# A change to a kernel

A Trainium2 kernel in raw Bass. Each change is traced through the code before it is run; then its result is given, and at the end why.

## The inputs

From the reference program:

~~~python
D_MODEL = 1024
BATCH = 1
SEQ = 1024
DEPTH = 1
MEM_LEN = 256
EXPAND = 2
D_MIX = EXPAND * D_MODEL
GLA_HEADS = 4
GLA_HEAD_K = 128
GLA_HEAD_V = 256
GLA_KEY_WIDTH = GLA_HEADS * GLA_HEAD_K
GLA_VAL_WIDTH = GLA_HEADS * GLA_HEAD_V
GLA_LOWRANK = 16
GLA_GATE_TAU = 16.0
HGRN_HEADS = 4
HGRN_HEAD_DIM = 128
HGRN_WIDTH = HGRN_HEADS * HGRN_HEAD_DIM
LB_FLOOR = 1e-30
XATTN_HEADS = 4
XATTN_HEAD_DIM = 128
XATTN_WIDTH = XATTN_HEADS * XATTN_HEAD_DIM
SPLIT_SIZES = (GLA_KEY_WIDTH, GLA_KEY_WIDTH, GLA_VAL_WIDTH, GLA_LOWRANK,
               HGRN_WIDTH, HGRN_WIDTH, HGRN_WIDTH,
               XATTN_WIDTH,
               D_MIX)
D_IN_PROJ = 6160
CHUNK = 16
NORM_EPS = 1e-6
PLE_DIM = 256
CHUNK_2 = 128
A_GROUPS = 8
A_GROUP_DIM = D_MODEL // A_GROUPS
A_WIDTH = A_GROUPS * A_GROUP_DIM
B_HEADS = 8
B_QK_DIM = 64
B_V_DIM = 2 * B_QK_DIM
B_QK_WIDTH = B_HEADS * 2 * B_QK_DIM
B_WIDTH = B_HEADS * B_V_DIM
Q_BLOCK = 128
ROPE_THETA = 10000.0
LN_EPS = 1e-5
RMS_EPS = 1e-5
def setup_inputs(seed=0):
    out = dict(first_inputs(seed))
    for name, value in second_inputs(seed + 1).items():
        if name != "x":
            out[name + "_2"] = value
    return out
def setup_inputs(seed=0):
    import zlib
    import numpy as np
    out = dict(_drawn_inputs(seed))
    spreads = {}
    factors = {'gla_b_gate': 3.449,
     'a_ln_g_2': 35.718,
     'a_ln_b_2': 64.0,
     'a_b_s_2': 8.0,
     'b_lam_q1_2': 3.693,
     'b_lam_k1_2': 8.0,
     'b_lam_q2_2': 64.0,
     'b_lam_k2_2': 64.0,
     'b_subln_g_2': 8.0}
    for name, (base, spread) in spreads.items():
        noise = np.random.default_rng([zlib.crc32(name.encode()), seed]).standard_normal(out[name].shape)
        drawn = base * np.exp(spread * noise) if base else spread * noise
        out[name] = __import__('jax').numpy.asarray(drawn.astype(out[name].dtype))
    for name, factor in factors.items():
        out[name] = (out[name] * factor).astype(out[name].dtype)
    return out
~~~

## The kernel

This version passes the check below. Parts that the changes do not touch are left out, as marked.

~~~python
from contextlib import ExitStack
import concourse.bass as bass
import concourse.mybir as mybir
import numpy as np
F32 = mybir.dt.float32
F32R = mybir.dt.float32r
I32 = mybir.dt.int32
ACT = mybir.ActivationFunctionType
ALU = mybir.AluOpType
AX = mybir.AxisListType
P = 128
TOK = 1024
D = 1024
KT = D // P
NT = TOK // P
HALF = 512
CB = 256
# ... lines 18 to 29 left out
LAM_INIT = 0.2
ALPHA = 2.0 ** 0.25
NEG = -1e30
# ... lines 33 to 38 stand in the diff
ROWS2 = GB + D
VA, QH, KH, VH, PG = 0, D, 2 * D, 3 * D, 4 * D
NORM, MEMN, GLAB, HLB, GLAN, HGN, XAN, SUBG, E1, E2, ROOT = 0, 8, 16, 20, 24, 26, 27, 28, 29, 30, 31
def build(nc, I, out):
# ... lines 43 to 48 left out
    mixT = dram("mixT", [2 * D, TOK])
    x2_dram = dram("x2_dram", [TOK, D])
    feat2 = dram("feat2", [ROWS2, TOK])
    tok2 = dram("tok2", [TOK, 5 * D])
    ybT = dram("ybT", [D, TOK])
    prodA = dram("prodA", [D, TOK])
    prodB = dram("prodB", [D, TOK])
    ctx = ExitStack()
    with ctx:
        def sb(name, shape, dt=F32, where=ctx):
            return where.enter_context(nc.sbuf_tensor(name, shape, dt))
        def sem(name):
            return ctx.enter_context(nc.semaphore(name))
        ident = sb("ident", [P, P])
# ... lines 63 to 68 left out
        small = sb("small", [P, 64])
# ... lines 70 to 110 left out
        with ExitStack() as own:
            X = sb("X", [P, NT, D], F32, own)
            fill = sb("fill", [P, 2, TOK], F32, own)
            bc = sb("bc", [P, 2, D], F32, own)
            xj = sb("xj", [P, D], F32, own)
            with ExitStack() as part:
                fterm = sb("fill_terms", [P, 4, TOK], F32, part)
# ... lines 118 to 120 left out
        with ExitStack() as own:
            sv = sb("sm_v", [P, D], F32, own)
            svn = sb("sm_vn", [P, D], F32, own)
            su = sb("sm_u", [P, 8, P], F32, own)
            sz = sb("sm_z", [P, 8, P], F32, own)
# ... lines 126 to 131 left out
        with ExitStack() as own:
# ... lines 133 to 142 left out
            dg = sb("da_gate", [P, TOK], F32, own)
            dy = sb("da_y", [P, TOK], F32, own)
            don = sb("da_on", [P, 2, P], F32, own)
# ... lines 146 to 152 left out
            dlam = sb("da_lam", [P, 8], F32, own)
        def bank(n, count=1):
# ... lines 155 to 158 left out
        ps_6, ps_7 = bank(6)[:, 0, :], bank(7)[:, 0, :]
        ps_fill = [ps_a[:, 0, :], ps_a[:, 1, :], ps_b[:, 0, :], ps_b[:, 1, :]]
        credits = {}
        def credited(name, engine, credit):
            s = sem(name)
# ... lines 164 to 168 left out
        w_loaded = [sem("w_loaded0"), sem("w_loaded1")]
        w_high = sem("w_high")
        w_split = credited("w_split", "pool", 2)
        tile_done = credited("tile_done", "pe", 8)
        tile_out = credited("tile_out", "act", 2)
        stored = [credited(f"stored{n}", "act", 16) for n in range(SLOTS)]
        phase = sem("phase")
        fill_in = [sem("fill_in0"), sem("fill_in1")]
        fill_tp = sem("fill_tp")
        fill_hi = sem("fill_hi")
        fill_lo = sem("fill_lo")
        step = sem("step")
# ... lines 181 to 193 left out
        class Segment:
            g, u = 0, 0
            def __init__(self, n, form, func, dest, at, scale=1.0):
                self.n, self.form, self.func, self.dest, self.at, self.scale = n, form, func, dest, at, scale
                self.place(Segment.g, Segment.u, 2, 0)
                Segment.g += n
                Segment.u += n if func is not None else 0
                self.u_end = Segment.u
            def place(self, g, u, stride, it0):
                self.first, self.stride = g, stride
                self.g0, self.u0, self.at0 = g - it0 * stride, u - it0 * stride, self.at - it0 * 2 * CB
        def alternate(segs, it0):
            g, u = segs[0].first, segs[0].u0
            for n, s in enumerate(segs):
                s.place(g + 2 * n, u + 2 * n, 2 * len(segs), it0)
            return segs
        Segment.g = Segment.u = 0
        gemm1 = [
            Segment(2, "F", ACT.Copy, feat1, Q1, P ** -0.5),
            Segment(2, "F", ACT.Copy, feat1, K1),
            Segment(4, "F", ACT.Copy, feat1, HQ),
            Segment(4, "T", ACT.Copy, tok1, 0),
            Segment(2, "T", ACT.Copy, tok1, D),
            Segment(2, "F", ACT.Copy, feat1, XQ),
            Segment(8, "F", ACT.Silu, feat1, GATE),
        ]
        gemm_out = [[Segment(4, "T", None, None, 0)] for h in range(2)]
        gemm2 = [
# ... lines 222 to 236 stand in the diff
                sp.wait_ge(w_split, pair * 2 + (b + 1))
# ... lines 238 to 251 stand in the diff
            act.wait_ge(tile_done, it * (4 * s.stride) + (4 * (s.g0 + b) + 12))
            act.wait_ge(w_loaded[b], it * (8 * s.stride) + (s.g0 // 2 + 2) * 16)
            nc.scalar.activation(w_hi[b][:], w_raw[:, b, :, :], ACT.Copy).then_inc(w_high, 1)
        PARTS = 4
        def gemm_part(pe, s, it, b, i, part):
            if part == 0:
                if i == 0:
                    pe.wait_ge(w_split, it * s.stride + (s.g0 + b + 3))
                pe.wait_ge(tile_out, it * (4 * s.stride) + (4 * (s.g0 + b) + i + 1))
            if s.form == "F":
                f, h = i // 2, i % 2
                for k in range(part * KT // PARTS, (part + 1) * KT // PARTS):
                    wh, wl = [x[b][:, k, f * P:(f + 1) * P] for x in (w_hi, w_lo)]
                    ah, al = [x[:, k, h * HALF:(h + 1) * HALF] for x in (at_hi, at_lo)]
                    nc.tensor.matmul(ps_gemm[i % 2], wh, ah, start=(k == 0), stop=False)
                    nc.tensor.matmul(ps_gemm[i % 2], wh, al, start=False, stop=False)
                    last = nc.tensor.matmul(ps_gemm[i % 2], wl, ah, start=False, stop=(k == KT - 1))
            else:
                for n in range(part * 2 * KT // PARTS, (part + 1) * 2 * KT // PARTS):
                    j, k = n // KT, n % KT
                    t = 2 * i + j
                    o = ps_gemm[i % 2][:, j * CB:(j + 1) * CB]
                    wh, wl = [x[b][:, k, :] for x in (w_hi, w_lo)]
                    ah, al = [x[:, k, t * P:(t + 1) * P] for x in (at_hi, at_lo)]
                    nc.tensor.matmul(o, ah, wh, start=(k == 0), stop=False)
                    nc.tensor.matmul(o, ah, wl, start=False, stop=False)
                    last = nc.tensor.matmul(o, al, wh, start=False, stop=(k == KT - 1))
            if part == PARTS - 1:
                last.then_inc(tile_done, 1)
# ... lines 281 to 287 left out
        def evacuate(act, s, it, b, i):
            t = 4 * (s.g0 + b) + i
            act.wait_ge(tile_done, it * (4 * s.stride) + (t + 9))
            act.wait_ge(stored[i], it * (16 * s.stride) + (s.u0 + b + 1) * 16)
            nc.scalar.activation(stage[:, i, :], ps_gemm[i % 2], s.func, scale=s.scale).then_inc(tile_out, 1)
            if s.form == "F":
                row = it * (2 * CB) + (s.at0 + b * CB + (i // 2) * P)
                to = s.dest[bass.ds(row, P), (i % 2) * HALF:(i % 2 + 1) * HALF]
                of = stage[:, i, :]
            else:
                col = it * (2 * CB) + (s.at0 + b * CB)
                to = s.dest[2 * i * P:2 * (i + 1) * P, bass.ds(col, CB)].rearrange("(t p) n -> p t n", p=P)
                of = stage[:, i, :].rearrange("p (t n) -> p t n", t=2)
            act.wait_ge(tile_out, it * (4 * s.stride) + (t + 3))
            act.dma_start(to, of).then_inc(stored[i], 16)
        def gemm_act(act, segs):
            for s in segs:
                with act.Fori(0, s.n // 2) as it:
                    for b in range(2):
                        if s.func is not None:
                            for i in range(4):
# ... lines 309 to 322 stand in the diff
                    for b in range(2):
                        for i in range(4):
                            dve.wait_ge(tile_done, it * 8 + (4 * (s.g0 + b) + i + 9))
                            x = X[:, 2 * i:2 * i + 2, bass.ds(it * (2 * CB) + (s.at0 + b * CB), CB)]
                            nc.vector.tensor_tensor(x, ps_gemm[i % 2].rearrange("p (t n) -> p t n", t=2), x,
                                                    ALU.add).then_inc(tile_out, 1)
        def all_stored(eng, segs):
            for n in range(SLOTS):
                eng.wait_ge(stored[n], 16 * (segs[-1].u_end + 1))
        def all_products(eng, segs):
            eng.wait_ge(tile_done, 4 * (segs[-1].first + segs[-1].n) + 8)
        consts_in, mem_ld, ss_done, rs_done = (sem(n) for n in ("consts_in", "mem_ld", "ss_done", "rs_done"))
        x_ld = [sem(f"x_ld{t}") for t in range(NT)]
        memw_ld = [sem("memw_ld0"), sem("memw_ld1")]
        scaled, mem_tp, mem_ev, mem_prod, mem_out = (
            sem(n) for n in ("scaled", "mem_tp", "mem_ev", "mem_prod", "mem_out"))
        def p0_sp(sp):
            sp.dma_start(mem_in[:], I["mem"].rearrange("(t p) d -> p t d", p=P)).then_inc(mem_ld, 16)
            for to, of in ((ident, "ident"), (cols, "cols"), (causal, "causal"), (w_up, "w_up")):
# ... lines 342 to 353 left out
        def p0_act(act):
            junk = stage[:].rearrange("p (a b) n -> p a (b n)", a=2)
            for t in range(MT + NT):
# ... lines 357 to 359 left out
                nc.scalar.activation(junk[:, t % 2], mem_in[:, t, :] if t < MT else x0[:, t - MT, :], ACT.Square,
                                     scale=D ** -0.5, accum_out=small[:, t:t + 1]).then_inc(ss_done, 1)
# ... lines 362 to 370 left out
            for b in range(2):
                act.wait_ge(w_loaded[b], 16)
                nc.scalar.activation(w_hi[b][:], w_raw[:, b, :, :], ACT.Copy).then_inc(w_high, 1)
# ... lines 374 to 437 left out
        gl_ld, gl_high, gl_low, gl_prod, gl_out = (sem(n) for n in ("gl_ld", "gl_high", "gl_low", "gl_prod", "gl_out"))
        z_prod, z_in, g_act, g_dve, g_st, k_st = (sem(n) for n in ("z_prod", "z_in", "g_act", "g_dve", "g_st", "k_st"))
        hf_ld = sem("hf_ld")
        lb_act, lb_dve = sem("lb_act"), sem("lb_dve")
# ... lines 442 to 467 left out
        def p1_act(act):
            act.wait_ge(gl_ld, 16)
            nc.scalar.activation(gl_hi[:], gl_raw[:], ACT.Copy).then_inc(gl_high, 1)
            for h in range(2):
                act.wait_ge(gl_prod, h + 1)
                nc.scalar.activation(glrT[:, h * HALF:(h + 1) * HALF], ps_b[0:16, h, :], ACT.Copy).then_inc(gl_out, 1)
# ... lines 474 to 510 left out
        def p1_dve(dve):
# ... lines 512 to 531 left out
            for h in range(HEADS):
# ... lines 533 to 550 left out
                nc.vector.tensor_copy(small[:, 0:1], small[:, 16:17]).then_inc(g_dve, 1)
        r_const, r_in, r_in_v, r_in_g = (sem(n) for n in ("r_const", "r_in", "r_in_v", "r_in_g"))
        r_b, r_D, r_E = (sem(n) for n in ("r_b", "r_D", "r_E"))
        r_Z = credited("r_Z", "pool", 16)
        r_sc = credited("r_sc", "pe", 1)
        r_kt = sem("r_kt")
        r_kTe = credited("r_kTe", "act", 1)
        r_kv = sem("r_kv")
# ... lines 559 to 562 left out
        r_ss, r_rs = sem("r_ss"), sem("r_rs")
# ... lines 564 to 622 left out
        def p2_dve(dve):
            dve.wait_ge(r_const, 32)
            for h0, nv, _ in groups():
                with dve.Fori(0, HEADS) as it:
                    for hf in range(2):
# ... lines 628 to 648 left out
                        for cc in range(CH):
                            c = 4 * hf + cc
                            h8 = 8 * h0 + c
                            if c < NT - 1:
# ... lines 653 to 656 left out
                                else:
                                    nc.vector.scalar_tensor_tensor(rS[:, 0:nv * P], rS[:, 0:nv * P], rdec[:, c:c + 1],
                                                                   ps_6[:, 0:nv * P], ALU.mult, ALU.add).then_inc(r_S, 1)
# ... lines 660 to 665 left out
                            for v in range(nv):
                                tok = slice(cc * P, (cc + 1) * P)
# ... lines 668 to 681 left out
        def p2_act(act):
            for h0, nv, scale in groups():
                with act.Fori(0, HEADS) as it:
                    for hf in range(2):
# ... lines 686 to 699 left out
                        for cc in range(CH):
# ... lines 701 to 703 left out
                            nc.scalar.activation(rjunk[:, 0:nv * P], ps_b[:, 1, 0:nv * P], ACT.Square,
                                                 scale=(nv * P) ** -0.5, accum_out=small[:, c:c + 1]).then_inc(r_ss, 1)
# ... lines 706 to 709 left out
                            nc.scalar.activation(ron[:, c % 2, 0:nv * P], ps_b[:, 1, 0:nv * P], ACT.Copy,
                                                 scale=small[:, 8 + c:9 + c]).then_inc(r_on, 1)
# ... lines 712 to 716 left out
        def rec_keys(act, it, h0, hf, cc):
            c = 4 * hf + cc
            if c < NT - 1:
                act.wait_ge(r_kt, it * 7 + (7 * h0 + c + 1))
                nc.scalar.activation(rkT[:, c % 2, :], ps_b[:, 0, (c % 2) * P:(c % 2 + 1) * P], ACT.Copy).then_inc(r_kTe, 1)
        def p2_pe(pe):
            for h0, nv, _ in groups():
                with pe.Fori(0, HEADS) as it:
                    for hf in range(2):
# ... lines 726 to 730 left out
                        for cc in range(CH):
                            c = 4 * hf + cc
                            h8 = 8 * h0 + c
                            tok = slice(cc * P, (cc + 1) * P)
# ... lines 735 to 755 left out
        def rec_products(pe, it, h0, hf, cc):
            c = 4 * hf + cc
            tok = slice(cc * P, (cc + 1) * P)
# ... lines 759 to 764 left out
            if c < NT - 1:
                if c == 0:
                    pe.wait_ge(r_kTe, it * 7 + (7 * h0 + 1))
                nc.tensor.transpose(ps_b[:, 0, (c % 2) * P:(c % 2 + 1) * P], rZ[:, 8, tok], ident[:]).then_inc(r_kt, 1)
        c_in, c_nm, c_r, c_t, c_te, c_o, c_ss, c_f, c_F = (
            sem(n) for n in ("c_in", "c_nm", "c_r", "c_t", "c_te", "c_o", "c_ss", "c_f", "c_F"))
        c_s, c_rs = sem("c_s"), sem("c_rs")
# ... lines 772 to 817 left out
        def p3_act(act):
            with act.Fori(0, HEADS) as it:
                for hf in range(2):
                    act.wait_ge(c_nm, it * 2 + (hf + 1))
                    for j in range(CH):
                        nc.scalar.activation(cp[:, j, :], ps_a[:, j // 2, (j % 2) * MEM:(j % 2 + 1) * MEM], ACT.Exp,
                                             bias=small[:, 4 + j:5 + j], scale=XSCALE,
                                             accum_out=small[:, 8 + j:9 + j]).then_inc(c_e, 1)
                    act.wait_ge(c_t, it * 2 + (hf + 1))
                    nc.scalar.activation(cpT[:].rearrange("p j m n -> p (j m n)"), ps_b[:].rearrange("p a n -> p (a n)"),
                                         ACT.Copy).then_inc(c_te, 1)
                    act.wait_ge(c_o, it * 2 + (hf + 1))
                    act.wait_ge(c_r, it * 2 + (hf + 1))
                    for j in range(CH):
                        nc.scalar.activation(cjunk[:, j, :], ps_6[:, j * P:(j + 1) * P], ACT.Square,
                                             scale=small[:, 16 + j:17 + j], accum_out=small[:, 20 + j:21 + j]).then_inc(c_ss, 1)
# ... lines 834 to 838 left out
        def p3_dve(dve):
            with dve.Fori(0, HEADS) as it:
                for hf in range(2):
# ... lines 842 to 846 left out
                    nc.vector.tensor_scalar(small[:, 4:8], small[:, 0:4], -XSCALE, None, ALU.mult).then_inc(c_nm, 1)
                    dve.wait_ge(c_e, it * 8 + (4 * hf + 8))
                    nc.vector.reciprocal(small[:, 12:16], small[:, 8:12]).then_inc(c_f, 1)
                    dve.wait_ge(c_f, it * 6 + (3 * hf + 2))
                    nc.vector.tensor_scalar(small[:, 16:20], small[:, 12:16], P ** -0.5, None, ALU.mult).then_inc(c_r, 1)
                    dve.wait_ge(c_rs, it * 4 + (2 * hf + 2))
                    nc.vector.tensor_tensor(small[:, 28:32], small[:, 24:28], small[:, 12:16], ALU.mult).then_inc(c_f, 1)
# ... lines 854 to 860 left out
                    tok = slice(hf * HALF, (hf + 1) * HALF)
                    nc.vector.scalar_tensor_tensor(cmx[:, tok], ps_7, cols[:, XAN:XAN + 1], cg[:, tok], ALU.mult,
                                                   ALU.mult).then_inc(c_mx, 1)
        x_in, bc_in, x2_st = sem("x_in"), sem("bc_in"), sem("x2_st")
        n_ss, n_rs, n_scaled, n_out, n_var, n_root = (sem(n) for n in ("n_ss", "n_rs", "n_scaled", "n_out", "n_var", "n_root"))
        FILLED0, FILLED1, FILLED2 = 2 * KT, 3 * KT, 4 * KT
        FILLED3 = 6 * KT
        def fill_load(sp, src, before, loads):
            for k in range(KT):
                if k >= 2:
                    sp.wait_ge(fill_lo, before + k - 1)
                sp.dma_start(fill[:, k % 2, :], src[k * P:(k + 1) * P, :]).then_inc(fill_in[k % 2], 16)
        def fill_high(act, loads):
            for k in range(KT):
                act.wait_ge(fill_in[k % 2], 16 * ((loads + k) // 2 + 1))
                nc.scalar.activation(at_hi[:, k, :], fill[:, k % 2, :], ACT.Copy).then_inc(fill_hi, 1)
# ... lines 877 to 893 left out
        def p4_act(act):
# ... lines 895 to 899 left out
            act.wait_ge(tile_out, 4 * (gemm_out[1][0].first + 4) + 2)
            for t in range(NT):
                if t:
                    act.wait_ge(n_ss, t)
                nc.scalar.activation(xj[:], X[:, t, :], ACT.Square, scale=D ** -0.5,
                                     accum_out=small[:, t:t + 1]).then_inc(n_ss, 1)
            for n in range(2 * KT):
                act.wait_ge(fill_tp, 2 * KT + n + 1)
                nc.scalar.activation(at_hi[:, n % KT, n // KT * HALF:(n // KT + 1) * HALF], ps_fill[n % 4],
                                     ACT.Copy).then_inc(fill_hi, 1)
        def p4_dve(dve):
# ... lines 911 to 917 left out
            for t in range(NT):
                dve.wait_ge(n_rs, 2 * t + 2)
                rs = small[:, 16 + t:17 + t]
                nc.vector.scalar_tensor_tensor(X[:, t, :], X[:, t, :], rs, bc[:, 0, :], ALU.mult,
                                               ALU.mult).then_inc(n_scaled, 1)
            for n in range(2 * KT):
                k, h = n % KT, n // KT
                dve.wait_ge(fill_hi, FILLED2 + n + 1)
                part = slice(h * HALF, (h + 1) * HALF)
                nc.vector.tensor_tensor(at_lo[:, k, part], ps_fill[n % 4], at_hi[:, k, part].bitcast(F32),
# ... lines 928 to 934 left out
        def p5_pe(pe):
            pe.wait_ge(fill_lo, FILLED3)
# ... lines 937 to 942 stand in the diff
        s_lo = credited("s_lo", "pool", 1)
        def p7_sp(sp):
# ... lines 945 to 949 left out
            with sp.Fori(0, NT) as it:
# ... lines 951 to 953 left out
                sp.dma_start(sv[:], tok2[bass.ds(row, P), VA:VA + D]).then_inc(s_in_v, 16)
                for to, at in ((su, UA), (sz, ZA)):
                    sp.dma_start(to[:], feat2[at:at + D, bass.ds(row, P)].rearrange("(g p) n -> p g n", p=P)).then_inc(s_in_u, 16)
        def p7_pool(pool):
            with pool.Fori(0, NT) as it:
                pool.wait_ge(s_st1, it * 4 + 2)
                root(pool, small[:, 2:3], small[:, 1:2], E2, s_rs, it * 2 + 1)
# ... lines 961 to 963 left out
        def p7_dve(dve):
            dve.wait_ge(s_const, 80)
            for g in range(8):
# ... lines 967 to 977 stand in the diff
                dve.wait_ge(s_rs, it * 2 + 2)
                nc.vector.tensor_scalar(sv[:], sv[:], small[:, 0:1], small[:, 2:3], ALU.subtract, ALU.mult).then_inc(s_st1, 1)
                dve.wait_ge(s_st1, it * 4 + 3)
                nc.vector.tensor_tensor(sv[:], sv[:], sgb[:, 0, :], ALU.mult).then_inc(s_st1, 1)
                dve.wait_ge(s_st1, it * 4 + 4)
                dve.wait_ge(s_p, it + 1)
                nc.vector.tensor_tensor(svn[:], sv[:], sgb[:, 1, :], ALU.add).then_inc(s_vn, 1)
# ... lines 985 to 987 left out
                                        ALU.add).then_inc(s_vn, 1)
                dve.wait_ge(s_vn, it * 2 + 2)
# ... lines 990 to 995 stand in the diff
            pe.wait_ge(s_ws, 1)
            with pe.Fori(0, NT) as it:
# ... lines 998 to 1004 left out
            gemm_pe(pe, gemm_a)
        d_const, d_in, d_in_v = sem("d_const"), sem("d_in"), sem("d_in_v")
        d_tab, d_taba = sem("d_tab"), sem("d_taba")
        d_rq = sem("d_rq")
        d_rk = sem("d_rk")
        d_tq, d_tk = sem("d_tq"), sem("d_tk")
# ... lines 1011 to 1013 left out
        d_x = sem("d_x")
        d_nm = sem("d_nm")
# ... lines 1016 to 1019 left out
        d_o = credited("d_o", "pe", 1)
        d_ss, d_rs = sem("d_ss"), sem("d_rs")
        d_on = credited("d_on", "dve", 1)
        d_F = credited("d_F", "pe", 2)
        d_y = credited("d_y", "dve", 1)
        d_st = credited("d_st", "act", 16)
        DSCALE = DK ** -0.5
        AT_GROUPS = sum((qb + 4) // 4 for qb in range(NT))
        def p8_sp(sp):
# ... lines 1029 to 1036 stand in the diff
                    for to, at in ((dq, QH), (dk, KH)):
# ... lines 1038 to 1045 stand in the diff
            for n, (a, b) in enumerate(((x1, c), (x2, s), (x2, c), (x1, s))):
                eng.tensor_tensor(tmp[:, n], a, b, ALU.mult).then_inc(done, 1)
            eng.wait_ge(done, it * 6 + 4)
            eng.tensor_tensor(x1, tmp[:, 0], tmp[:, 1], ALU.subtract).then_inc(done, 1)
# ... lines 1050 to 1066 stand in the diff
            turns = dang[:, 1]
            link(dve, nc.vector.tensor_tensor(dang[:, 0], dpos[:].rearrange("p (t o) -> p t o", o=1).broadcast_to([P, NT, 32]),
                                              dfr[:].broadcast_to([P, NT, 32]), ALU.mult))
# ... lines 1070 to 1080 left out
            nc.vector.memset(dlam[:, 6:8], 0.0).then_inc(d_tab, 1)
            link(dve, nc.vector.tensor_tensor(dlv[:, 0:4:2, :], dlv[:, 0:4:2, :], dlv[:, 1:4:2, :], ALU.mult))
            nc.vector.tensor_reduce(dlam[:, 0:2], dlv[:, 0:4:2, :], AX.X, ALU.add).then_inc(d_tab, 1)
            dve.wait_ge(d_taba, 3)
            link(dve, nc.vector.tensor_tensor(dlam[:, 4:5], dlam[:, 3:4], dlam[:, 2:3], ALU.subtract))
            link(dve, nc.vector.tensor_scalar(dlam[:, 5:6], dlam[:, 4:5], -LAM_INIT, None, ALU.add))
            link(dve, nc.vector.tensor_scalar(dlam[:, 6:7], cols[:, SUBG:SUBG + 1], 1.0 - LAM_INIT, None, ALU.mult))
            with dve.Fori(0, B_HEADS) as it:
# ... lines 1089 to 1093 left out
                for qb in range(NT):
                    n = (qb + 1) * P
                    dve.wait_ge(d_e, it * 16 + (2 * qb + 4))
                    nc.vector.reciprocal(small[:, 8:10], small[:, 4:6]).then_inc(d_x, 1)
                    dve.wait_ge(d_x, it * 56 + (7 * qb + 5))
                    nc.vector.tensor_tensor(small[:, 10:11], small[:, 9:10], dlam[:, 5:6], ALU.mult).then_inc(d_x, 1)
                    dve.wait_ge(d_x, it * 56 + (7 * qb + 6))
                    nc.vector.tensor_scalar(dp[:, 1, 0:n], dp[:, 1, 0:n], small[:, 10:11], None, ALU.mult).then_inc(d_x, 1)
                    dve.wait_ge(d_x, it * 56 + (7 * qb + 7))
# ... lines 1103 to 1120 stand in the diff
                x = it * 56 + (7 * qb + 2 * m)
                diag = flat[:, qb * P:(qb + 1) * P]
                dve.wait_ge(d_s, it * 16 + (2 * qb + m + 2))
                nc.vector.tensor_tensor(diag, diag, causal[:], ALU.add).then_inc(d_x, 1)
                dve.wait_ge(d_x, x + 1)
                nc.vector.reduce_max(small[:, m:m + 1], flat[:, 0:(qb + 1) * P], AX.X).then_inc(d_x, 1)
                dve.wait_ge(d_x, x + 2)
                nc.vector.tensor_scalar(small[:, 2 + m:3 + m], small[:, m:m + 1], -DSCALE, None, ALU.mult).then_inc(d_nm, 1)
        def p8_act(act):
            act.wait_ge(d_tab, 1)
            for n in range(2):
# ... lines 1132 to 1140 stand in the diff
                                  ).then_inc(d_in_v, 16)
                    act.wait_ge(d_y, it * 8 + 1)
# ... lines 1143 to 1153 stand in the diff
                            if j == 0:
                                act.wait_ge(d_o, it * 8 + (qb + 1))
                            nc.scalar.activation(daT[:, 4 * j:4 * j + w, :].rearrange("p a n -> p (a n)"), ps_6[:, 0:w * P],
                                                 ACT.Copy).then_inc(d_ate, 1)
# ... lines 1158 to 1169 stand in the diff
        def attention_exp(act, it, qb):
            act.wait_ge(d_a, it * 8 + (qb + 1))
            for m, ps in enumerate((ps_a, ps_b)):
                act.wait_ge(d_nm, it * 16 + (2 * qb + m + 1))
                n = (qb + 1) * P
                nc.scalar.activation(dp[:, m, 0:n], ps[:].rearrange("p a n -> p (a n)")[:, 0:n], ACT.Exp,
# ... lines 1176 to 1183 stand in the diff
                        for t in range(NT):
# ... lines 1185 to 1200 stand in the diff
                            pe.wait_ge(d_ate, it * AT_GROUPS + (g + 1))
                            for b in range(w):
                                kb = 4 * j + b
# ... lines 1204 to 1223 stand in the diff
                pe.wait_ge(d_e, it * 16 + (2 * qb + m + 1))
                rows = slice(m * DK, (m + 1) * DK)
                for a in range(0, n, HALF):
                    w = min(HALF, n - a)
                    last = nc.tensor.matmul(ps[:, a // HALF, 0:w], dqT[rows, qb * P:(qb + 1) * P], dkT[rows, a:a + w],
# ... lines 1229 to 1235 stand in the diff
            gemm_sp(sp, gemm_b)
            all_stored(sp, gemm_b)
            for k in range(KT):
                if k:
                    sp.wait_ge(m_sum, 2 * k)
                for n, of in enumerate((feat2[GA:GA + D, :], prodA, feat2[GB:GB + D, :], prodB)):
                    sp.dma_start(fterm[:, n, :], of[k * P:(k + 1) * P, :]).then_inc(m_in, 16)
            gemm_sp(sp, gemm_last)
            sp.wait_ge(m_sum, 2 * KT)
# ... lines 1245 to 1250 left out
            for t in range(NT):
                if t >= 2:
                    sp.wait_ge(p_out, t - 1)
                sp.dma_start(fill[:, t % 2, :], tok2[t * P:(t + 1) * P, PG:PG + D]).then_inc(pg_in, 16)
                sp.wait_ge(pg_in, 16 * (t + 1))
# ... lines 1256 to 1259 left out
        def p9_pe(pe):
            pe.wait_ge(fill_lo, FILLED3 + KT)
            gemm_pe(pe, gemm_b)
# ... lines 1263 to 1272 left out
            gemm_pe(pe, gemm_last)
        def p9_act(act):
            fill_high(act, 2 * KT)
# ... lines 1276 to 1288 stand in the diff
                dve.wait_ge(m_sum, 2 * k + 1)
                if k >= 2:
                    dve.wait_ge(fill_lo, FILLED3 + KT + k - 1)
                nc.vector.tensor_tensor(fill[:, k % 2, :], fterm[:, 0, :], fterm[:, 2, :], ALU.add).then_inc(m_sum, 1)
                dve.wait_ge(fill_hi, FILLED3 + KT + k + 1)
                nc.vector.tensor_tensor(at_lo[:, k, :], fill[:, k % 2, :], at_hi[:, k, :].bitcast(F32),
                                        ALU.subtract).then_inc(fill_lo, 1)
# ... lines 1296 to 1302 stand in the diff
                                               ALU.add).then_inc(p_out, 1)
# ... lines 1304 to 1310 stand in the diff
                    last = nc.vector.bn_stats(st[:, 6 * n:6 * n + 6], X[:, t, n * HALF:(n + 1) * HALF])
                link(dve, last)
                nc.vector.bn_aggr(small[:, 0:2], st).then_inc(n_var, 1)
                dve.wait_ge(n_root, 2 * t + 2)
                link(dve, nc.vector.tensor_scalar(X[:, t, :], X[:, t, :], small[:, 0:1], small[:, 2:3], ALU.subtract, ALU.mult))
# ... lines 1316 to 1319 left out
        def _(sp):
# ... lines 1321 to 1329 left out
            p4_sp(sp)
            phase_end(sp, 5)
            gemm_sp(sp, gemm2)
# ... lines 1333 to 1339 stand in the diff
            phase_end(sp, 8)
            p9_sp(sp)
        @block.gpsimd
        def _(pool):
# ... lines 1344 to 1353 left out
            for t in range(NT):
                pool.wait_ge(n_ss, t + 1)
                root(pool, small[:, 16 + t:17 + t], small[:, t:t + 1], E1, n_rs, 2 * t + 1)
# ... lines 1357 to 1440 left out
def kernel(**inputs):
# ... lines 1442 to 1448 left out
    weights = np.concatenate([blocks(w) for w in (
# ... lines 1450 to 1480 left out
    feed, I = {}, {}
# ... lines 1482 to 1484 left out
        I[name] = nc.dram_tensor(f"in_{name}", v.shape, mybir.dt.from_np(v.dtype), kind="ExternalInput").ap()
# ... lines 1486 to 1489 left out
~~~

## The check

Each version is built for the chip and then run in the instruction-level simulator with its race detector on. The run must end, and the outputs must be finite and agree with the reference within bounds. A version can fail by a data race, a semaphore race, a deadlock, NaN or inf, wrong values, a read of memory that it has not written, or a refusal by the build. The simulator fills memory that was never written with NaN and refuses most reads of bytes that still belong to an earlier tile.

## Change 1, to the kernel above

~~~diff
--- before.py
+++ after.py
@@ -33,6 +33,7 @@
 TWO_PI_HI = 6.28125
 TWO_PI_LO = 2 * np.pi - TWO_PI_HI
 ROUND = 1.5 * 2.0 ** 23
+TOTAL_BLOCKS = (6 + 2 + 9 + 1 + 3) * D // CB
 Q1, K1, HQ, HF, XQ, GATE = 0, 512, 1024, 1536, 2048, 2560
 ROWS1 = GATE + 2 * D
 UA, ZA, ZB, GA, GB = 0, 1024, 2048, 3072, 4096
@@ -222,15 +223,6 @@
             Segment(12, "T", ACT.Copy, tok2, QH),
             Segment(4, "F", ACT.Silu, feat2, ZB),
         ]
-        beside_attention = (
-            (0, 2, alternate([Segment(4, "T", ACT.Gelu, tok2, VA), Segment(4, "F", ACT.Gelu, feat2, UA)], 0)),
-            (2, 4, alternate([Segment(4, "F", ACT.Silu, feat2, ZA), Segment(4, "T", ACT.Sigmoid, tok2, PG)], 2)),
-            (4, 8, alternate([Segment(8, "F", ACT.Sigmoid, feat2, GA)], 4)),
-        )
-        gemm_a = [Segment(4, "F", ACT.Copy, prodA, 0)]
-        gemm_b = [Segment(4, "F", ACT.Copy, prodB, 0)]
-        gemm_last = [Segment(2, "T", None, None, c) for c in (0, 2 * CB)]
-        BLOCKS = Segment.g
         def load_pair(sp, pair):
             for b in range(2):
                 row = sp.snap(pair * (2 * P) + b * P)
@@ -238,14 +230,14 @@
                 sp.dma_start(w_raw[:, b, :, :].rearrange("p k n -> p (k n)"),
                              I["weights"][bass.ds(row, P), :]).then_inc(w_loaded[b], 16)
         def gemm_sp(sp, segs):
-            with sp.Fori(segs[0].first // 2 + 1, min((segs[-1].first + segs[-1].n) // 2 + 1, BLOCKS // 2)) as pair:
+            with sp.Fori(segs[0].first // 2 + 1, min((segs[-1].first + segs[-1].n) // 2 + 1, TOTAL_BLOCKS // 2)) as pair:
                 load_pair(sp, pair)
         def split_low(pool, it, b):
             pool.wait_ge(w_high, it * 2 + (b + 1))
             pool.tensor_tensor(w_lo[b][:], w_raw[:, b, :, :], w_hi[b][:].bitcast(F32),
                                ALU.subtract).then_inc(w_split, 1)
         def low_of(pool, segs):
-            with pool.Fori(segs[0].first // 2 + 1, min((segs[-1].first + segs[-1].n) // 2 + 1, BLOCKS // 2)) as it:
+            with pool.Fori(segs[0].first // 2 + 1, min((segs[-1].first + segs[-1].n) // 2 + 1, TOTAL_BLOCKS // 2)) as it:
                 for b in range(2):
                     split_low(pool, it, b)
         def split_high(act, s, it, b):
@@ -309,14 +301,40 @@
                                 evacuate(act, s, it, b, i)
                         if s is not gemm_last[-1]:
                             split_high(act, s, it, b)
-        def beside_part(pe, segs, it, n):
-            pair, b, i, part = n // (8 * PARTS), n // (4 * PARTS) % 2, n // PARTS % 4, n % PARTS
-            gemm_part(pe, segs[pair], it, b, i, part)
-        def beside_out(act, segs, it, n):
-            pair, b, i = n // 8, n // 4 % 2, n % 4
-            evacuate(act, segs[pair], it, b, i)
-            if i == 3:
-                split_high(act, segs[pair], it, b)
+        class Beside:
+            def __init__(self, h0, h1, segs, shares):
+                self.h0, self.h1, self.segs = h0, h1, alternate(segs, h0)
+                self.parts = len(segs) * 8 * PARTS
+                self.cuts = [round(self.parts * sum(shares[:n]) / sum(shares)) for n in range(len(shares) + 1)]
+            def products(self, pe, it, slot):
+                for n in range(self.cuts[slot], self.cuts[slot + 1]):
+                    pair, b, i, part = n // (8 * PARTS), n // (4 * PARTS) % 2, n // PARTS % 4, n % PARTS
+                    gemm_part(pe, self.segs[pair], it, b, i, part)
+            def tiles(self, slot):
+                return range(self.cuts[slot] // PARTS, self.cuts[slot + 1] // PARTS)
+            def results(self, act, it, slot):
+                for n in self.tiles(slot):
+                    s, b, i = self.segs[n // 8], n // 4 % 2, n % 4
+                    evacuate(act, s, it, b, i)
+                    if i == 3:
+                        split_high(act, s, it, b)
+            def lows(self, pool, it, slot):
+                for n in self.tiles(slot):
+                    if n % 4 == 3:
+                        split_low(pool, it * len(self.segs) + (self.segs[0].g0 // 2 + n // 8 + 1), n // 4 % 2)
+            def weights(self, sp, it):
+                for n in range(len(self.segs)):
+                    load_pair(sp, it * len(self.segs) + (self.segs[0].g0 // 2 + n + 1))
+        SLOT_SHARES = [4] + [2, 2] * NT
+        beside_attention = (
+            Beside(0, 2, [Segment(4, "T", ACT.Copy, tok2, VA), Segment(4, "F", ACT.Copy, feat2, UA)], SLOT_SHARES),
+            Beside(2, 4, [Segment(4, "F", ACT.Copy, feat2, ZA), Segment(4, "T", ACT.Copy, tok2, PG)], SLOT_SHARES),
+            Beside(4, 8, [Segment(8, "F", ACT.Copy, feat2, GA)], SLOT_SHARES),
+        )
+        gemm_a = [Segment(4, "F", ACT.Copy, prodA, 0)]
+        gemm_b = [Segment(4, "F", ACT.Copy, prodB, 0)]
+        gemm_last = [Segment(2, "T", None, None, c) for c in (0, 2 * CB)]
+        assert Segment.g == TOTAL_BLOCKS
         def gemm_dve_add(dve, segs):
             for s in segs:
                 with dve.Fori(0, s.n // 2) as it:
@@ -937,6 +955,7 @@
             gemm_pe(pe, gemm2)
         s_const, s_in_v, s_in_u = sem("s_const"), sem("s_in_v"), sem("s_in_u")
         s_ws, s_vn, s_st1, s_rs = sem("s_ws"), sem("s_vn"), sem("s_st1"), sem("s_rs")
+        s_f = sem("s_f")
         s_p = credited("s_p", "pe", 1)
         s_y = credited("s_y", "dve", 1)
         s_hi = credited("s_hi", "act", 1)
@@ -967,11 +986,11 @@
                 last = nc.vector.tensor_tensor(sws[:, g, :], sws[:, g, :], swm[:], ALU.mult)
             last.then_inc(s_ws, 1)
             with dve.Fori(0, NT) as it:
-                dve.wait_ge(s_in_v, it * 16 + 16)
+                dve.wait_ge(s_f, it * 3 + 1)
                 for n in range(2):
                     last = nc.vector.bn_stats(sst[:, n, :], sv[:, n * HALF:(n + 1) * HALF])
                 last.then_inc(s_st1, 1)
-                dve.wait_ge(s_in_u, it * 32 + 32)
+                dve.wait_ge(s_f, it * 3 + 3)
                 dve.wait_ge(s_st1, it * 4 + 1)
                 nc.vector.tensor_tensor(su[:], su[:], sz[:], ALU.mult)
                 nc.vector.bn_aggr(small[:, 0:2], sst[:].rearrange("p a n -> p (a n)")).then_inc(s_st1, 1)
@@ -990,6 +1009,11 @@
                 nc.vector.tensor_tensor(sya[:], sya[:], su[:], ALU.mult).then_inc(s_y, 1)
         def p7_act(act):
             with act.Fori(0, NT) as it:
+                act.wait_ge(s_in_v, it * 16 + 16)
+                nc.scalar.activation(sv[:], sv[:], ACT.Gelu).then_inc(s_f, 1)
+                act.wait_ge(s_in_u, it * 32 + 32)
+                nc.scalar.activation(su[:], su[:], ACT.Gelu).then_inc(s_f, 1)
+                nc.scalar.activation(sz[:], sz[:], ACT.Silu).then_inc(s_f, 1)
                 act.wait_ge(s_y, it + 2)
                 nc.scalar.activation(at_hi[:, :, bass.ds(it * P, P)], sya[:], ACT.Copy).then_inc(s_hi, 1)
         def p7_pe(pe):
@@ -1029,8 +1053,8 @@
             for to, of in ((dposi[:], I["positions"]), (dfr[:, 0, :], I["freq"].partition_broadcast(P)),
                            (dlv[:].rearrange("p a n -> p (a n)"), I["lam"].partition_broadcast(P))):
                 sp.dma_start(to, of).then_inc(d_const, 16)
-            for h0, h1, segs in beside_attention:
-                with sp.Fori(h0, h1) as it:
+            for gemm in beside_attention:
+                with sp.Fori(gemm.h0, gemm.h1) as it:
                     row = sp.snap(it * P)
                     sp.wait_ge(d_ek, it + 1)
                     sp.wait_ge(d_eq, it + 1)
@@ -1038,8 +1062,7 @@
                         sp.dma_start(to[:].rearrange("p t m a n -> p t (m a n)"),
                                      tok2[:, at:at + D].rearrange("(t p) n -> p t n", p=P)[:, :, bass.ds(row, P)]
                                      ).then_inc(d_in, 16)
-                    for n in range(len(segs)):
-                        load_pair(sp, it * len(segs) + (segs[0].g0 // 2 + n + 1))
+                    gemm.weights(sp, it)
         def rope(eng, x, tmp, done, it):
             x1, x2 = x[:, :, :, 0, :], x[:, :, :, 1, :]
             c, s = [dcs[:, n].broadcast_to([P, NT, 2, 32]) for n in range(2)]
@@ -1050,17 +1073,16 @@
             eng.tensor_tensor(x2, tmp[:, 2], tmp[:, 3], ALU.add).then_inc(done, 1)
         def p8_pool(pool):
             pool.wait_ge(d_taba, 3)
-            for h0, h1, segs in beside_attention:
-                every = NT // (2 * len(segs))
-                with pool.Fori(h0, h1) as it:
+            for gemm in beside_attention:
+                with pool.Fori(gemm.h0, gemm.h1) as it:
                     pool.wait_ge(d_in, it * 32 + 32)
                     rope(pool, dk, dtk, d_rk, it)
+                    gemm.lows(pool, it, 0)
                     for qb in range(NT):
                         pool.wait_ge(d_ss, it * 8 + (qb + 1))
                         root(pool, small[:, 13:14], small[:, 12:13], E2, d_rs, it * 16 + (2 * qb + 1))
-                        if qb % every == every - 1:
-                            n = qb // every
-                            split_low(pool, it * len(segs) + (segs[0].g0 // 2 + n // 2 + 1), n % 2)
+                        gemm.lows(pool, it, 1 + 2 * qb)
+                        gemm.lows(pool, it, 2 + 2 * qb)
         def p8_dve(dve):
             dve.wait_ge(d_const, 48)
             link(dve, nc.vector.tensor_copy(dpos[:], dposi[:]))
@@ -1103,18 +1125,26 @@
                     dve.wait_ge(d_at, it * AT_GROUPS + (sum((q + 4) // 4 for q in range(qb)) + 1))
                     nc.vector.scalar_tensor_tensor(da[:, 0:n], dp[:, 0, 0:n], small[:, 8:9], dp[:, 1, 0:n], ALU.mult,
                                                    ALU.add).then_inc(d_a, 1)
+                    if qb:
+                        outputs_norm(dve, it, qb - 1)
                     if qb < NT - 1:
                         scores_max(dve, it, qb + 1)
-                    dve.wait_ge(d_rs, it * 16 + (2 * qb + 2))
-                    dve.wait_ge(d_F, it * 8 + (qb + 1))
-                    nc.vector.tensor_scalar(don[:, qb % 2, :], ps_7[:, 0:P], small[:, 13:14], None, ALU.mult).then_inc(d_on, 1)
-                    if qb == 0:
+                    if qb == 1:
                         dve.wait_ge(d_in_v, it * 32 + 32)
                         dve.wait_ge(d_st, it * 16 + 16)
-                    dve.wait_ge(d_F, it * 8 + (qb + 3))
-                    tok = slice(qb * P, (qb + 1) * P)
-                    nc.vector.scalar_tensor_tensor(dy[:, tok], ps_7[:, P:2 * P], dlam[:, 6:7], dg[:, tok], ALU.mult,
-                                                   ALU.mult).then_inc(d_y, 1)
+                    if qb:
+                        outputs_gate(dve, it, qb - 1)
+                outputs_norm(dve, it, NT - 1)
+                outputs_gate(dve, it, NT - 1)
+        def outputs_norm(dve, it, qb):
+            dve.wait_ge(d_rs, it * 16 + (2 * qb + 2))
+            dve.wait_ge(d_F, it * 8 + (qb + 1))
+            nc.vector.tensor_scalar(don[:, qb % 2, :], ps_7[:, 0:P], small[:, 13:14], None, ALU.mult).then_inc(d_on, 1)
+        def outputs_gate(dve, it, qb):
+            dve.wait_ge(d_F, it * 8 + (qb + 3))
+            tok = slice(qb * P, (qb + 1) * P)
+            nc.vector.scalar_tensor_tensor(dy[:, tok], ps_7[:, P:2 * P], dlam[:, 6:7], dg[:, tok], ALU.mult,
+                                           ALU.mult).then_inc(d_y, 1)
         def scores_max(dve, it, qb):
             for m, ps in enumerate((ps_a, ps_b)):
                 flat = ps[:].rearrange("p a n -> p (a n)")
@@ -1132,9 +1162,8 @@
                 nc.scalar.activation(dcs[:, n], dcs[:, n], ACT.Sin).then_inc(d_taba, 1)
             act.wait_ge(d_tab, 2)
             nc.scalar.activation(dlam[:, 2:4], dlam[:, 0:2], ACT.Exp).then_inc(d_taba, 1)
-            for h0, h1, segs in beside_attention:
-                with act.Fori(h0, h1) as it:
-                    per = len(segs)
+            for gemm in beside_attention:
+                with act.Fori(gemm.h0, gemm.h1) as it:
                     row = act.snap(it * P)
                     act.wait_ge(d_o, it * 8 + 1)
                     act.dma_start(dv[:], tok2[:, VH:VH + D].rearrange("(t p) n -> p t n", p=P)[:, :, bass.ds(row, P)]
@@ -1143,11 +1172,11 @@
                     act.dma_start(dg[:], feat2[ZB:ZB + D, :][bass.ds(row, P), :]).then_inc(d_in_v, 16)
                     act.wait_ge(d_tq, it + 1)
                     nc.scalar.activation(dqT[:], ps_a[:].rearrange("p a n -> p (a n)"), ACT.Copy).then_inc(d_eq, 1)
+                    gemm.results(act, it, 0)
+                    attention_exp(act, it, 0)
                     g = 0
                     for qb in range(NT):
-                        n = (qb + 1) * P
-                        if qb == 0:
-                            attention_exp(act, it, qb)
+                        gemm.results(act, it, 1 + 2 * qb)
                         for j in range((qb + 4) // 4):
                             w = min(4, qb + 1 - 4 * j)
                             act.wait_ge(d_at, it * AT_GROUPS + (g + 2))
@@ -1158,12 +1187,10 @@
                             g += 1
                         if qb < NT - 1:
                             attention_exp(act, it, qb + 1)
-                        for n in range(per - 1):
-                            beside_out(act, segs, it, per * qb + n)
+                        gemm.results(act, it, 2 + 2 * qb)
                         act.wait_ge(d_o, it * 8 + (qb + 2))
                         nc.scalar.activation(djunk[:], ps_7[:, 0:P], ACT.Square, scale=P ** -0.5,
                                              accum_out=small[:, 12:13]).then_inc(d_ss, 1)
-                        beside_out(act, segs, it, per * qb + per - 1)
                     act.wait_ge(d_y, it * 8 + 9)
                     act.dma_start(ybT[bass.ds(it * P, P), :], dy[:]).then_inc(d_st, 16)
             act.wait_ge(d_st, 16 * (B_HEADS + 1))
@@ -1176,8 +1203,8 @@
                                      bias=small[:, 2 + m:3 + m], scale=DSCALE,
                                      accum_out=small[:, 4 + m:5 + m]).then_inc(d_e, 1)
         def p8_pe(pe):
-            for h0, h1, segs in beside_attention:
-                with pe.Fori(h0, h1) as it:
+            for gemm in beside_attention:
+                with pe.Fori(gemm.h0, gemm.h1) as it:
                     pe.wait_ge(d_e, it * 16 + 2)
                     for x, ps, done, ready in ((dq, ps_a, d_tq, d_rq), (dk, ps_b, d_tk, d_rk)):
                         pe.wait_ge(ready, it * 6 + 6)
@@ -1185,16 +1212,15 @@
                             last = nc.tensor.transpose(ps[:, t // 4, (t % 4) * P:(t % 4 + 1) * P],
                                                        x[:, t].rearrange("p m a n -> p (m a n)"), ident[:])
                         last.then_inc(done, 1)
+                    gemm.products(pe, it, 0)
                     pe.wait_ge(d_eq, it + 2)
                     pe.wait_ge(d_ek, it + 2)
                     attention_scores(pe, it, 0)
-                    per = len(segs) * PARTS
                     g = 0
                     for qb in range(NT):
                         if qb < NT - 1:
                             attention_scores(pe, it, qb + 1)
-                        for n in range(per // 2):
-                            beside_part(pe, segs, it, qb * per + n)
+                        gemm.products(pe, it, 1 + 2 * qb)
                         pe.wait_ge(d_a, it * 8 + (qb + 2))
                         for j in range((qb + 4) // 4):
                             w = min(4, qb + 1 - 4 * j)
@@ -1204,20 +1230,21 @@
                                 last = nc.tensor.transpose(ps_6[:, b * P:(b + 1) * P], da[:, kb * P:(kb + 1) * P], ident[:])
                             last.then_inc(d_at, 1)
                             g += 1
-                        for n in range(per // 2, per * 3 // 4):
-                            beside_part(pe, segs, it, qb * per + n)
+                        gemm.products(pe, it, 2 + 2 * qb)
+                        if qb:
+                            outputs_transpose(pe, it, qb - 1)
                         pe.wait_ge(d_ate, it * AT_GROUPS + (g + 1))
                         if qb == 0:
                             pe.wait_ge(d_in_v, it * 32 + 32)
                         pe.wait_ge(d_on, it * 8 + (qb + 1))
-                        pe.wait_ge(d_y, it * 8 + (qb + 1))
                         for kb in range(qb + 1):
                             last = nc.tensor.matmul(ps_7[:, 0:P], daT[:, kb, :], dv[:, kb, :], start=(kb == 0), stop=(kb == qb))
                         last.then_inc(d_o, 1)
-                        for n in range(per * 3 // 4, per):
-                            beside_part(pe, segs, it, qb * per + n)
-                        pe.wait_ge(d_on, it * 8 + (qb + 2))
-                        nc.tensor.transpose(ps_7[:, P:2 * P], don[:, qb % 2, :], ident[:]).then_inc(d_F, 1)
+                    outputs_transpose(pe, it, NT - 1)
+        def outputs_transpose(pe, it, qb):
+            pe.wait_ge(d_on, it * 8 + (qb + 2))
+            pe.wait_ge(d_y, it * 8 + (qb + 1))
+            nc.tensor.transpose(ps_7[:, P:2 * P], don[:, qb % 2, :], ident[:]).then_inc(d_F, 1)
         def attention_scores(pe, it, qb):
             n = (qb + 1) * P
             for m, ps in enumerate((ps_a, ps_b)):
@@ -1229,7 +1256,7 @@
                                             start=True, stop=True)
                 last.then_inc(d_s, 1)
         m_in = sem("m_in")
-        m_sum = sem("m_sum")
+        m_sum, m_gate, pg_gate = sem("m_sum"), sem("m_gate"), sem("pg_gate")
         p_in, p_prod, p_out, pg_in, o_st, f_ld = (sem(n) for n in ("p_in", "p_prod", "p_out", "pg_in", "o_st", "f_ld"))
         def p9_sp(sp):
             fill_load(sp, ybT, FILLED3, 2 * KT)
@@ -1276,13 +1303,20 @@
             gemm_act(act, gemm_b)
             all_products(act, gemm_b)
             for k in range(KT):
+                act.wait_ge(m_in, 64 * (k + 1))
+                for n in (0, 2):
+                    nc.scalar.activation(fterm[:, n, :], fterm[:, n, :], ACT.Sigmoid).then_inc(m_gate, 1)
                 act.wait_ge(m_sum, 2 * k + 2)
                 nc.scalar.activation(at_hi[:, k, :], fill[:, k % 2, :], ACT.Copy).then_inc(fill_hi, 1)
+            for t in range(NT):
+                act.wait_ge(pg_in, 16 * (t + 1))
+                nc.scalar.activation(fill[:, t % 2, :], fill[:, t % 2, :], ACT.Sigmoid).then_inc(pg_gate, 1)
             gemm_act(act, gemm_last)
         def p9_dve(dve):
             fill_low(dve, FILLED3)
             all_products(dve, gemm_b)
             for k in range(KT):
+                dve.wait_ge(m_gate, 2 * k + 2)
                 dve.wait_ge(m_in, 64 * (k + 1))
                 link(dve, nc.vector.tensor_tensor(fterm[:, 0, :], fterm[:, 0, :], fterm[:, 1, :], ALU.mult))
                 nc.vector.tensor_tensor(fterm[:, 2, :], fterm[:, 2, :], fterm[:, 3, :], ALU.mult).then_inc(m_sum, 1)
@@ -1296,7 +1330,7 @@
             dve.wait_ge(x_in, 32)
             for t in range(NT):
                 dve.wait_ge(p_prod, t + 1)
-                dve.wait_ge(pg_in, 16 * (t + 1))
+                dve.wait_ge(pg_gate, t + 1)
                 link(dve, nc.vector.tensor_tensor(fill[:, t % 2, :], ps_a[:].rearrange("p a n -> p (a n)"),
                                                   fill[:, t % 2, :], ALU.mult))
                 nc.vector.scalar_tensor_tensor(X[:, t, :], X[:, t, :], ALPHA, fill[:, t % 2, :], ALU.mult,
@@ -1304,7 +1338,7 @@
             dve.wait_ge(p_out, NT)
             gemm_dve_add(dve, gemm_last)
             dve.wait_ge(bc_in, 48)
-            dve.wait_ge(tile_out, 4 * BLOCKS + 2)
+            dve.wait_ge(tile_out, 4 * TOTAL_BLOCKS + 2)
             for t in range(NT):
                 st = small[:, 16:28]
                 for n in range(2):
@@ -1333,7 +1367,7 @@
             all_stored(sp, gemm2)
             phase_end(sp, 6)
             p8_sp(sp)
-            all_stored(sp, beside_attention[-1][2])
+            all_stored(sp, beside_attention[-1].segs)
             phase_end(sp, 7)
             p7_sp(sp)
             gemm_sp(sp, gemm_a)
~~~

### Trace

1. Hunks in order.
- `TOTAL_BLOCKS` replaces `BLOCKS` in `gemm_sp`, `low_of` and the final `tile_out` wait.
- `Beside` replaces `beside_part`/`beside_out`. It cuts the side GEMM into 17 slots, and its segments now use `ACT.Copy`.
- p7 adds `s_f` and three in-place activations on `sv`, `su`, `sz`.
- p8 sp loads through `gemm.weights`; pool, act and pe follow the slots.
- p8 DVE delays norm and gate by one `qb`. PE delays the `don` transpose by one `qb` and moves the `d_y` wait from the output matmul to that transpose (bank 7).
- p9 adds `m_gate`, `pg_gate` and in-place Sigmoids on `fterm` and `fill`.

2. Block count. The segments are 24 (gemm1), 8 (gemm_out), 16 (gemm2), 8+8+8 beside, 4, 4 and 4, which makes 84. `TOTAL_BLOCKS` = 21*1024//256 = 84, so `assert Segment.g == TOTAL_BLOCKS` holds. Arguments are still constructed in the old order, so g and u numbers are unchanged.

3. Cuts for 64 parts: 0,7,11,14,18,21,25,28,32,36,39,43,46,50,53,57,60,64. Divided by 4 these give 0,1,2,3,4,5,6,7,8,9,9,10,11,...,16. Each slot closes at most one tile, slot 9 closes none, and slot 16 closes tile 15. For 32 parts the quotients are 0,1,1,1,2,2,3,3,4,4,5,5,5,6,6,7,7,8. Every tile appears once, and ACT evacuates it in the slot where PE finishes it.

4. Can PE and ACT block each other over `tile_out`? PE tile T waits for T+1 with credit 2, so tile T-2 must be out. That tile belongs to an earlier slot. Slot 1+2qb on PE needs ACT's slot 2qb, which follows exp(qb). That exp needs `scores_max(qb)`, and its scores were issued in PE's previous trip. Slot 2+2qb needs ACT's slot 1+2qb, which follows square(qb-1), whose `d_o` is already issued. No cycle appears.

5. Weight splits. `lows` runs after root(qb). It needs `w_high` from results slots 1+2qb and 2+2qb, both before square(qb) on ACT. Block B is split from the end of block B-2, so PE starts B at least one whole block of tiles later. At a trip boundary, tile 0 uses the block split at tile 7 and tile 4 uses the block split at tile 15. `load_pair` keeps its pair indices. Counts agree with `it * len(self.segs) + (g0 // 2 + n // 8 + 1)`.

6. Delayed norm. `outputs_norm(qb-1)` waits for `d_rs` 2qb, which is root(qb-1), and `d_F` qb, which covers transposes through qb-3. `don` has two slots, so its reuse is covered. Square(qb) overwrites `small[:,12]` only after `d_o(qb)`. That matmul waited for `d_on` qb+1, hence norm(qb-1), hence root(qb-1). `small[:,13]` closes through the same chain.

7. Gate and `dy`. The first gate is issued at qb=1, directly after waits on `d_in_v` 32 and `d_st` 16, so `dg` is loaded and the old `dy` stored. The tail calls norm(7) and gate(7), and PE has transpose(7) after its loop. So none of these delayed calls is left over at the trip boundary.

8. Bank 7 in a middle trip. The old matmul had both `d_on` and `d_y` at qb+1. With `d_y` credit 1, that second wait meant gate(qb-1) had finished. Now PE at qb issues `outputs_transpose(qb-1)`, whose `d_y` wait is it*8+qb, meaning only gate(qb-2). It then waits for `d_ate` and `d_on` qb+1 and issues the output matmul into `ps_7[:, 0:P]`.

9. What orders gate(qb-1) against matmul(qb)? The gate reads `ps_7[:, P:2*P]` after `d_F` it*8+qb+2, the transpose just issued. On DVE it also sits behind `scores_max(qb+1)`. The matmul's `d_ate` comes from ACT's daT copies, which need `d_at` and, through it, da(qb). DVE issues da(qb) before norm(qb-1) and gate(qb-1). `d_on` comes from norm(qb-1), also before the gate. Neither wait implies the gate, and the gate waits for nothing that follows the matmul.

10. First trip, qb=1, it=0: transpose(0) raises `d_F` to 3. PE passes `d_ate` and `d_on` 2, then starts matmul(1) in columns 0:128. DVE passes `d_F` 3 and reads columns 128:256. The bytes are disjoint, but `ps_7 = bank(7)[:, 0, :]` puts both in one bank across all quadrants. The Trainium skill's PSUM page says a TensorE write and a VectorE read of one bank and quadrant at once raise `PSUM_COLLISION`, disjoint columns included, and that guarding must be by bank. Nothing closes this. Square(qb) on ACT can likewise read bank 7 beside gate(qb-1).

11. p7. Gelu on `sv` waits for `s_in_v`; Gelu on `su` and Silu on `sz` follow `s_in_u`. DVE waits for `s_f` 3it+1 before bn_stats and 3it+3 before `su*sz`. The sp reuse waits (lines 951 to 953) are left out. ACT's wait for `s_y` it+2 comes after its own `s_f` increments, so no cycle forms.

12. p9. ACT gates `fterm` 0 and 2 after `m_in` 64(k+1), and DVE waits for `m_gate` 2k+2. The next load waits for `m_sum` 2k. GA's eight blocks cover both GA and GB, and both halves receive Sigmoid. PG gets Sigmoid before `pg_gate` t+1, and the refill waits for `p_out` t-1. ACT delays the split of blocks 82 and 83, but blocks 80 and 81 were split during gemm_b, and sp's load of pair 41 needs only those. No cycle is visible, though PE's lines 1263 to 1272 are left out.

13. Values. VA, UA, ZA, GA, GB and PG each receive their old function once, at their consumer. ZB keeps Silu in gemm2.

14. Weighing. Deadlock, slot and value questions close on printed lines. The one open fault is the unordered bank-7 pair from the dropped `d_y` wait, first met at head 0, qb=1. If conflicts were judged only by bytes, the version would probably run correctly, since the columns are disjoint. The forecast is a PSUM bank conflict reported as a data race.

Verdict before the run: it fails with a data race (chance of passing: 40 in 100).

### Result

The version failed with a data race.

~~~text
PsumBankConflict: PSUM bank conflict (core 0): DVE READ(bank7) and the earlier PE WRITE(bank7) both use PSUM bank 7, partitions 0-31, and nothing orders them: the earlier instruction is PE instruction #8681 and engine DVE is only synchronized with PE instructions through #8679.
Prior Instruction I-11484 :  PE Matmult out=[dt.float32@bank7_set:[[512, 128], [1, 128]]] in=[dt.float32@da_v_set+128:[[1024, 128], [1, 128]], dt.float32@da_aT_set+128:[[1024, 128], [1, 128]]] start_tensor_calc=False stop_tensor_calc=True tile_size=(128, 128) tile_position=(0, 0)  update:S[d_o]++1
Current Instruction I-6177 : DVE TensorScalarPtr wait:S[d_F]>=R[DVE_tmp_6174] out=[dt.float32@da_y_set:[[1024, 128], [1, 128]]] in=[dt.float32@bank7_set+128:[[512, 128], [1, 128]], dt.float32@da_lam_set+6:[[8, 128], [1, 1]], dt.float32@da_gate_set:[[1024, 128], [1, 128]]] op0=AluOpType.mult reverse0=False op1=AluOpType.mult reverse1=False apply_transpose=False is_tensor_scalar_addr=False is_scalar_tensor_tensor=True is_tensor_tensor_scan=False negate_second_output=False  update:S[d_y]++1
~~~

## Trying a fix

Step 10 found it: the DVE read of `bank7_set+128` is gate(qb-1), and PE #8681, which updates `d_o`, is matmul(qb). DVE is synchronized only through #8679, the transpose likely. The output matmul needs its `d_y` wait for gate(qb-1) back.

~~~diff
--- before.py
+++ after.py
@@ -1238,4 +1238,5 @@
                             pe.wait_ge(d_in_v, it * 32 + 32)
                         pe.wait_ge(d_on, it * 8 + (qb + 1))
+                        pe.wait_ge(d_y, it * 8 + (qb + 1))
                         for kb in range(qb + 1):
                             last = nc.tensor.matmul(ps_7[:, 0:P], daT[:, kb, :], dv[:, kb, :], start=(kb == 0), stop=(kb == qb))
~~~

With credit 1, `d_y` at it*8+qb+1 means gate(qb-1) is finished, or the previous trip's last gate at qb 0. The matmul's write, and square(qb) behind it, then follow that read. No cycle appears: gate(qb-1) needs scores(qb+1) and transpose(qb-1), both issued earlier on PE. The delayed norm and slots stay. The main risk is a second fault in p7 or p9, where reuse waits are left out. Chance of passing: 87 in 100.

The patched version passed the check.

The run confirms that the restored `d_y` wait orders the bank-7 pair and that no second fault shows; the patched version was not run on a chip. It cures the fault. It gives up the overlap of matmul(qb) with gate(qb-1), while the delayed norm, slots and transpose stay. The `d_y` wait left in `outputs_transpose` is now redundant. "gate(qb-1) needs scores(qb+1)" is false at `qb` 7: no scores follow.

## Why change 1 failed

The rule comes from the Trainium skill's PSUM page: a TensorE write and a VectorE read of one bank and quadrant need an order, even at disjoint columns.

Before the change, the output matmul itself waited for `d_y` at `it * 8 + (qb + 1)`. With credit 1 that count meant that the preceding gate had finished its read.

A chip would be exposed too: the page measured such overlaps as `PSUM_COLLISION` with wrong reads. This kernel on a chip: not run.

The trace in hindsight. Steps 8 to 10 decided it, and they hold.

Step 5 is false where it says "tile 0 uses the block split at tile 7". With two segments, the next trip's tile 0 uses the block split at tile 11, and tile 7's split serves tile 12. With one segment, tile 0 uses tile 3's split and tile 4 uses tile 7's. The fault does not depend on it.

Steps 4 and 5 also pass over slot 0: `gemm.results(act, it, 0)` stands before `attention_exp(act, it, 0)`, so at `qb` 0 ACT's slot 2qb does not follow exp(qb), and `gemm.lows(pool, it, 0)` stands before any root. Neither adds a wait that could block PE.

Step 10's second pair, square(qb) beside gate(qb-1), is closed by the same wait in the patched version: square(qb) waits for `d_o`, and that matmul now follows the gate.

Steps 11 and 12 left `sv` reuse and PE's p9 order to lines left out. The patched version keeps that code, and the check raised nothing there. Step 14's "Deadlock, slot and value questions close on printed lines" is therefore false, since those reuse waits and PE's lines are not printed.

To carry over. When a change moves the wait that covers a PSUM read to another instruction, recount with its credit which read it still covers. Then compare by bank and quadrant, not by columns, every later access of another engine with the accesses still open.
